# A change to a kernel

A Trainium2 kernel in raw Bass. Each change is traced through the code before it is run; then its result is given, and at the end why.

## The inputs

From the reference program:

~~~python
D_MODEL = 1024
BATCH = 1
SEQ = 256
DEPTH = 2
HEAD_DIM = 64
N_ATTN_HEADS = 8
N_KV_HEADS = 2
GQA_GROUP = N_ATTN_HEADS // N_KV_HEADS
ATTN_WIDTH = N_ATTN_HEADS * HEAD_DIM
KV_WIDTH = N_KV_HEADS * HEAD_DIM
ROPE_DIM = HEAD_DIM // 4
ROPE_THETA = 500000.0
DILATED_PATTERNS = ((128, 1), (512, 4), (2048, 16))
ATTN_BLOCK = 128
SSM_HEAD_DIM = 64
SSM_HEADS = 16
SSM_INNER = SSM_HEADS * SSM_HEAD_DIM
SSM_GROUPS = 2
D_STATE = 128
CONV_WIDTH = 4
CHUNK = 128
CONV_CH = SSM_INNER + 2 * SSM_GROUPS * D_STATE
MIX_WIDTH = ATTN_WIDTH + SSM_INNER
Q_END = ATTN_WIDTH
K_END = Q_END + KV_WIDTH
V_END = K_END + KV_WIDTH
Z_END = V_END + SSM_INNER
XBC_END = Z_END + CONV_CH
IN_PROJ = XBC_END + SSM_HEADS
FFN_HIDDEN = ((8 * D_MODEL + 3 * 256 - 1) // (3 * 256)) * 256
EPS = 1e-5
DEPTH_2 = 4
N_HEADS = D_MODEL // HEAD_DIM
D_FF = 2816
NORM_EPS = 1e-6
N_MIXERS = 3
REL_BUCKETS = 32
REL_MAX_DIST = 1024
QBLK = 128
A_KV_HEADS = 2
A_WINDOW = 128
B_KV_GROUPS = 4
CMP_LEN = 32
def setup_inputs(seed=0):
    out = dict(first_inputs(seed))
    for name, value in second_inputs(seed + 1).items():
        if name != "x":
            out[name + "_2"] = value
    return out
def setup_inputs(seed=0):
    import zlib
    import numpy as np
    out = dict(_drawn_inputs(seed))
    spreads = {}
    factors = {}
    for name, (base, spread) in spreads.items():
        noise = np.random.default_rng([zlib.crc32(name.encode()), seed]).standard_normal(out[name].shape)
        drawn = base * np.exp(spread * noise) if base else spread * noise
        out[name] = __import__('jax').numpy.asarray(drawn.astype(out[name].dtype))
    for name, factor in factors.items():
        out[name] = (out[name] * factor).astype(out[name].dtype)
    return out
~~~

## The kernel

This version passes the check below. Parts that the changes do not touch are left out, as marked.

~~~python
import math
from contextlib import ExitStack
import numpy as np
import concourse.bass as bass
from concourse import mybir
F32 = mybir.dt.float32
F32R = mybir.dt.float32r
I32 = mybir.dt.int32
ALU = mybir.AluOpType
ACT = mybir.ActivationFunctionType
AX_X = mybir.AxisListType.X
P = 128
SEQ = 256
NT = SEQ // P
# ... lines 15 to 30 left out
ROPE_DIM, ROPE_THETA = HD // 4, 500000.0
# ... lines 32 to 55 left out
def constants():
# ... lines 57 to 66 left out
    half = ROPE_DIM // 2
    for m in range(P):
        if m % HD < half:
            rot[m + half, m] = -1.0
        elif m % HD < ROPE_DIM:
            rot[m - half, m] = 1.0
# ... lines 73 to 83 left out
    put("invf", np.array([f[p % HD % half] if p % HD < ROPE_DIM else 0.0 for p in range(P)])[:, None])
# ... lines 85 to 98 left out
class Stage:
    def __init__(self, kind, block=0, layer=0, half=0, j=0):
        self.kind, self.block, self.layer, self.half, self.j = kind, block, layer, half, j
def plan_stages():
    st = []
    for l in range(2):
        st.append(Stage("hybrid", layer=l))
        st.append(Stage("ffn", block=1, layer=l, half=0))
    st.append(Stage("final"))
    for i in range(4):
        st.append(Stage("ffn", block=2, layer=i, half=0))
        st.append(Stage("ABCA"[i], layer=i, j=i // 3))
        st.append(Stage("ffn", block=2, layer=i, half=1))
# ... lines 112 to 123 left out
def build_block(nc, T, out, stages):
    a = b = units = pairs = proj = gains = dups = outs = pre = post = 0
    for k, s in enumerate(stages):
        s.k = k
        s.a0, s.b0, s.unit0, s.pair0, s.proj0 = a, b, units, pairs, proj
        s.gain0, s.dup0, s.out0, s.pre, s.post = gains, dups, outs, pre, post
        outs += s.kind != "final"
        pre += s.kind != "final"
        post += s.kind in ("A", "B", "C") or (s.kind == "ffn" and s.block == 2)
# ... lines 133 to 135 left out
        elif s.kind == "final":
# ... lines 137 to 144 left out
    with ctx:
        def sb(name, shape, dt=F32):
            return ctx.enter_context(nc.sbuf_tensor(name, shape, dt))
        def sem(name):
            return ctx.enter_context(nc.semaphore(name))
# ... lines 150 to 176 left out
        xn = ar(6144, 2048).rearrange("p (t d) -> p t d", t=NT)
        gain_b = ar(8192, 1024)
        bias = ar(0, 6144).rearrange("p (h c) -> p h c", h=NH)
        qT2 = ar(9216, 2048).rearrange("p (u t) -> p u t", u=8)
        kT2 = ar(11264, 2048).rearrange("p (u t) -> p u t", u=8)
        v2 = ar(13312, 2048).rearrange("p (t d) -> p t d", t=NT)
        probs = [ar(at, 768).rearrange("p (h c) -> p h c", h=2) for at in (15360, 16128, 6144)]
        probT = ar(16896, 1536).rearrange("p (b c) -> p b c", b=2)
        junk = ar(16896, 1024)
        diag = ar(17920, 256).rearrange("p (t c) -> p t c", t=NT)
        gs = ar(16384, 512).rearrange("p (b t) -> p b t", b=2)
        sg = ar(15360, 512).rearrange("p (b t) -> p b t", b=2)
        hh32 = ar(15872, 512).rearrange("p (b t) -> p b t", b=2)
        v2b = ar(13312, 1024).rearrange("p (t d) -> p t d", t=NT)
        w2dup = ar(14336, 512).rearrange("p (m e d) -> p m e d", m=2, e=2)
        kcd = ar(16384, 128).rearrange("p (g h n) -> p g h n", g=BG, h=2)
        vcb = ar(14912, 256).rearrange("p (g d) -> p g d", g=BG)
        gates = ar(15168, 96).rearrange("p (t c) -> p t c", t=NT)
        craw = ar(15360, 1024).rearrange("p (m u t) -> p m u t", m=2, u=2)
        zsh = ar(16896, 4 * 272).rearrange("p (g t) -> p g t", g=BG)
        zpos = [ar(6144, 1024), ar(7168, 1024)]
        hidt = ar(15360, 512).rearrange("p (m c) -> p m c", m=2)
        hidr = ar(7168, 1024)
        pc = ar(6144, 1024)
        pcT = ar(7168, 1024).rearrange("p (g t) -> p g t", g=BG)
        zsil = ar(0, 2048).rearrange("p (t d) -> p t d", t=NT)
        upad = ar(2048, CT * 260).rearrange("p (c t) -> p c t", c=CT)
        cos = ar(5168, 256)
        sin = ar(5424, 256)
        conv = ar(8192, CT * SEQ).rearrange("p (c t) -> p c t", c=CT)
        qT1 = ar(11264, 1024).rearrange("p (u t) -> p u t", u=4)
        kraw1 = ar(12288, 256)
        kT1 = ar(12544, 512).rearrange("p (u t) -> p u t", u=2)
        v1 = ar(13056, 256).rearrange("p (t d) -> p t d", t=NT)
        xs = ar(13312, 2048).rearrange("p (t d) -> p t d", t=NT)
        ropet = ar(15360, 1024).rearrange("p (a c) -> p a c", a=2)
        mTs = [ar(at, 2048).rearrange("p (h l) -> p h l", h=SSM_HEADS) for at in (2048, 8192)]
        cbT = ar(4096, 512).rearrange("p (c g l) -> p c g l", c=NT, g=SSM_GROUPS)
        btok = ar(4608, 256).rearrange("p (g n) -> p g n", g=SSM_GROUPS)
        xdt = ar(15360, 2048).rearrange("p (t d) -> p t d", t=NT)
        st0 = ar(17408, 1024)
        xdec = ar(11264, 1024)
        y = xn
        rows = ar(0, 512).rearrange("p (k c) -> p k c", k=4)
        posb = ar(512, 256)
        setup_const = ar(11264, CONST_COLS - KEPT_COLS)
        setup_t = ar(1024, 1536).rearrange("p (k c) -> p k c", k=6)
        bias_rev = ar(9216, 16 * 256).rearrange("p (h c) -> p h c", h=NH)
        bias_row = ar(15360, 384)
        ssx, rstdx, nrstdx, eps_y = sm(2), sm(2), sm(2), sm(2)
        ssy, rstdy = sm(4), sm(2)
        ms = sm(8)
        rstd = sm(8)
        mhalf = sm(8)
        ssg = sm(4)
        nmax = sm(8).rearrange("p (b c) -> p b c", b=2)
        den = sm(8).rearrange("p (b c) -> p b c", b=2)
        rden = sm(8).rearrange("p (b c) -> p b c", b=2)
        esink = sm(8).rearrange("p (b c) -> p b c", b=2)
        sarg = sm(8).rearrange("p (b c) -> p b c", b=2)
        sinks = sm(32).rearrange("p (j h) -> p j h", j=2)
        nsinks = sm(32).rearrange("p (j h) -> p j h", j=2)
        dtb, alog, dskip = (sm(32).rearrange("p (l h) -> p l h", l=2) for _ in range(3))
        apos = sm(32).rearrange("p (l h) -> p l h", l=2)
        shared = sm(288)
        dt_raw, dt_x, dt_u, dt_w, dt_ln, dt_e, dt_d, dt, da = (shared[:, 32 * i:32 * i + 32] for i in range(9))
        cs = sm(48)
        csd = sm(16)
        ecs1, dec0 = sm(16), sm(16)
        ones = sm(128)
        hid2, cmx, cden, gexp = shared[:, 0:128], shared[:, 128:160], shared[:, 160:192], shared[:, 192:288]
        rtab = sm(16)
        acc = ctx.enter_context(nc.psum_tensor("acc", [P, 4, 512], F32))
        gu = ctx.enter_context(nc.psum_tensor("gu", [P, 2, 512], F32))
        tp = ctx.enter_context(nc.psum_tensor("tp", [P, 2, 512], F32))
        accx = acc[:, :, :].rearrange("p (t h) n -> p t (h n)", t=NT)
        a_full = [sem("a_full0"), sem("a_full1")]
        b_full = [sem("b_full0"), sem("b_full1")]
        a_hi, a_lo, a_used = sem("a_hi"), sem("a_lo"), sem("a_used")
        b_hi, b_lo, b_used = sem("b_hi"), sem("b_lo"), sem("b_used")
        x_ready = [sem("x_ready0"), sem("x_ready1")]
        loaded, cols_ps, rows_ps = sem("loaded"), sem("cols_ps"), sem("rows_ps")
# ... lines 259 to 265 stand in the diff
        gain_full = sem("gain_full")
        proj_out = [sem("proj_out0"), sem("proj_out1")]
        k_dup = sem("k_dup")
        score_ready, soft_ready, exp_ready, rden_ready, prob_ready = sem("score_ready"), sem("soft_ready"), sem("exp_ready"), sem("rden_ready"), sem("prob_ready")
        pt_ready, pt_act, pt_dve = sem("pt_ready"), sem("pt_act"), sem("pt_dve")
        o_ready, o_hi, o_lo = sem("o_ready"), sem("o_hi"), sem("o_lo")
        rope_pe, rope_dve = sem("rope_pe"), sem("rope_dve")
        tap3, conved, silued = sem("tap3"), sem("conved"), sem("silued")
        x_turned, xs_act, xs_dve, bc_half, bc_out = sem("x_turned"), sem("xs_act"), sem("xs_dve"), sem("bc_half"), sem("bc_out")
        dt_neg, dt_exp, dt_one, dt_log, dt_done = sem("dt_neg"), sem("dt_exp"), sem("dt_one"), sem("dt_log"), sem("dt_done")
        cs_ps, cs_out, decays, xdec_ready = sem("cs_ps"), sem("cs_out"), sem("decays"), sem("xdec_ready")
        row_ps, seg_ready, seg_exp, m_ready = sem("row_ps"), sem("seg_ready"), sem("seg_exp"), sem("m_ready")
        state_ps, state_out, ydiag_ps, yoff_ps = sem("state_ps"), sem("state_out"), sem("ydiag_ps"), sem("yoff_ps")
        skip_ready, y_ready = sem("skip_ready"), sem("y_ready")
        zsh_clear, zsh_full, w2_full = sem("zsh_clear"), sem("zsh_full"), sem("w2_full")
        z_ready, z_hi, z_lo = sem("z_ready"), sem("z_hi"), sem("z_lo")
        cmp_hid, hid_turned, hid_out, hid_rep = sem("cmp_hid"), sem("hid_turned"), sem("hid_out"), sem("hid_rep")
        cmp_kv, ckv_out = sem("cmp_kv"), sem("ckv_out")
        cmp_s, cmp_sub, cmp_exp, cmp_p = sem("cmp_s"), sem("cmp_sub"), sem("cmp_exp"), sem("cmp_p")
        cmp_pt, cmp_pt_out = sem("cmp_pt"), sem("cmp_pt_out")
        flip_ready, flip_act, final_sq = sem("flip_ready"), sem("flip_act"), sem("final_sq")
        stored = sem("stored")
        scratch = nc.dram_tensor("bias_rows", (NH, 384), F32).ap()
        def slot_sources(s, i):
            w_in = {"hybrid": "w_in", "A": "a_w_in_2", "B": "b_w_in_2", "C": "c_w_in_2"}[s.kind]
            w_out = {"hybrid": "w_out", "A": "a_w_out_2", "B": "b_w_out_2", "C": "c_w_out_2"}[s.kind]
            l = s.layer if s.kind == "hybrid" else s.j if s.kind == "A" else 0
            n_proj = KINDS[s.kind][0]
            n_all = KINDS[s.kind][1]
            n_out = OUT_SLOTS[s.kind]
            if i < n_proj:
                c0, width = proj_columns(s, i)
                src = T[w_in][l].rearrange("(k p) n -> p k n", p=P)[:, :, c0:c0 + width]
                return [(k0, width, src[:, k0:k0 + 4, :]) for k0 in (0, 4)]
            if i < n_all - n_out:
                m, half = (i - n_proj) // 2, (i - n_proj) % 2
                src = T["b_cmp_w1_2"][0, m].rearrange("(k p) n -> p k n", p=P)[:, half * 8:half * 8 + 8, :]
                return [(k0, 256, src[:, k0:k0 + 4, :]) for k0 in (0, 4)]
            r = 2 * (i - (n_all - n_out))
            src = T[w_out][l].rearrange("(k p) n -> p k n", p=P)
            return [(4 * e, 256, src[:, r + e, :].rearrange("p (k n) -> p k n", k=4)) for e in range(2)]
        def proj_columns(s, i):
            if s.kind == "hybrid":
                kind, r = HY_SLOTS[i]
                first = {"q": 0, "kv": C_K, "xbc": C_XBC, "z": C_Z, "dt": C_DT}[kind]
                return first + 256 * r, SSM_HEADS if kind == "dt" else 256
            if s.kind == "B" and i == 10:
                return 2560, 48
            if s.kind == "B" and i < 6:
                return 256 * (4, 5, 0, 1, 2, 3)[i], 256
            if s.kind == "A":
                return 256 * (0, 4, 1, 2, 3)[i], 256
            return 256 * i, 256
        def slot_words(s, i):
            return proj_columns(s, i)[1] if i < KINDS[s.kind][0] else 256
        def a_view(buf, n):
            return buf[:, n % 2, :].rearrange("p (k n) -> p k n", k=8)
        def stage_slot(n):
            for s in stages:
                if s.kind != "final" and s.a0 <= n < s.a0 + (FT if s.kind == "ffn" else KINDS[s.kind][1]):
                    return s, n - s.a0
            return None, 0
        def hi_slot_a(act, n, width=256, par=None):
            par = n % 2 if par is None else par
            act.wait_ge(a_full[par], fills(n, par, 32))
            if not isinstance(n, int) or n >= 2:
                act.wait_ge(a_used, n - 1)
            nc.scalar.activation(a_view(hi_a, par)[:, :, 0:width], a_view(raw_a, par)[:, :, 0:width],
                                 ACT.Copy).then_inc(a_hi, 1)
        def fills(n, par, per):
            if isinstance(n, int):
                return per * (n // 2 + 1)
            return n * (per // 2) + (2 - par) * (per // 2)
        def lo_slot_a(dve, n, width=256, par=None):
            par = n % 2 if par is None else par
            dve.wait_ge(a_hi, n + 1)
            nc.vector.tensor_tensor(a_view(lo_a, par)[:, :, 0:width], a_view(raw_a, par)[:, :, 0:width],
                                    a_view(hi_a, par)[:, :, 0:width].bitcast(F32), ALU.subtract).then_inc(a_lo, 1)
        def hi_slot_b(act, m, par):
            act.wait_ge(b_full[par], fills(m, par, 16))
            if not isinstance(m, int) or m >= 2:
                act.wait_ge(b_used, m - 1)
            nc.scalar.activation(hi_b[:, par, :], raw_b[:, par, :], ACT.Copy).then_inc(b_hi, 1)
        def lo_slot_b(dve, m, par):
            dve.wait_ge(b_hi, m + 1)
            nc.vector.tensor_tensor(lo_b[:, par, :], raw_b[:, par, :], hi_b[:, par, :].bitcast(F32),
                                    ALU.subtract).then_inc(b_lo, 1)
        def ahead_a(split, eng, n):
            s, i = stage_slot(n)
            if s is not None:
                split(eng, n, 256 if s.kind == "ffn" else slot_words(s, i))
        turn_bank = acc[:, :, :].rearrange("p (t h) (k c) -> p t h k c", t=NT, k=4)
        turn_others = [gu[:, 0, :], gu[:, 1, :], tp[:, 0, :], tp[:, 1, :]]
        def turn_y_pe(pe, L):
            for tt in range(NT):
                pe.wait_ge(yn_ready, 2 * L + tt + 1)
                for kt in range(KT):
                    mm = nc.tensor.transpose(turn_others[kt // 2][:, (kt % 2) * 256 + tt * P:(kt % 2) * 256 + (tt + 1) * P],
                                             y[:, tt, kt * P:(kt + 1) * P], ident)
                    if tt and kt % 2:
                        mm.then_inc(yturned, 1)
        def turn_y_act(act, L, col):
            for q in range(4):
                act.wait_ge(yturned, 4 * L + q + 1)
                for e in range(2):
                    kt = 2 * q + e
                    ins = nc.scalar.activation(oT_hi[:, 4 + kt, :], turn_others[q][:, e * 256:(e + 1) * 256],
                                               ACT.Copy, scale=col(kt))
                ins.then_inc(yturn_hi, 1)
        def turn_y_dve(dve, L, col):
            for q in range(4):
                dve.wait_ge(yturn_hi, 4 * L + q + 1)
                for e in range(2):
                    kt = 2 * q + e
                    ins = nc.vector.scalar_tensor_tensor(oT_lo[:, 4 + kt, :], turn_others[q][:, e * 256:(e + 1) * 256],
                                                         col(kt), oT_hi[:, 4 + kt, :].bitcast(F32), ALU.mult, ALU.subtract)
                ins.then_inc(yturn_lo, 1)
        def col(k, r):
            return cols[:, k, r:r + 1]
        def pre_col(s):
            if s.kind == "hybrid":
                return lambda kt: col(1, 8 * s.layer + kt)
            if s.kind == "ffn" and s.block == 1:
                return lambda kt: col(1, 16 + 8 * s.layer + kt)
            which = 2 if s.kind != "ffn" else 4 * s.half
            r = (s.layer % 2) * 48 + which * 8
            return lambda kt: col(2 + s.layer // 2, r + kt)
        def eps_of(s):
            return EPS1 if s.kind == "hybrid" or (s.kind == "ffn" and s.block == 1) or s.kind == "final" else EPS2
        def post_gain(s):
            return T["norm_g_2"][s.layer, 3 if s.kind != "ffn" else 1 + 4 * s.half]
        def wait_x(eng, s, t, h):
            if s.k:
                eng.wait_ge(x_ready[t], 2 * (s.k - 1) + h + 1)
            elif t == 0 and h == 0:
                eng.wait_ge(loaded, 16 * LOADS)
                eng.wait_ge(setup_dve, 1)
        def keep_warm(n):
            for _ in range(n):
                nc.tensor.matmul(tp[:, 0, 0:P], ident, C("flip"), start=True, stop=True)
        def pre_pe(pe, s):
            if s.k and stages[s.k - 1].kind != "final":
                keep_warm(WARM_PRE)
            for t in range(NT):
                for h in range(2):
# ... lines 411 to 416 stand in the diff
        def pre_act(act, s):
            col = pre_col(s)
            for t in range(NT):
                for h in range(2):
                    act.wait_ge(turned, 4 * s.pre + 2 * t + h + 1)
                    if t == 0 and h == 0 and s.k == 0:
                        wait_x(act, s, 0, 0)
                    for kt in range(4 * h, 4 * h + 4):
                        ins = nc.scalar.activation(xT_hi[:, kt, t * P:(t + 1) * P], turn_bank[:, t, h, kt % 4, :],
                                                   ACT.Copy, scale=col(kt))
                    ins.then_inc(turn_hi, 1)
                square_x(act, s, t)
        def square_x(act, s, t):
            wait_x(act, s, t, 1)
            act.drain()
            nc.scalar.activation(junk, x[:, t, :], ACT.Square, scale=D ** -0.5, accum_out=ssx[:, t:t + 1]).then_inc(sq_act, 1)
        def by_t(v):
            return v.rearrange("p (t c) -> p t c", t=NT)
        def rows_act(act, s):
            act.wait_ge(rb_ps, s.pre + 1)
            nc.scalar.activation(rb, tp[:, 1, 0:256], ACT.Copy).then_inc(rb_ready, 1)
        def pre_dve(dve, s):
            col = pre_col(s)
            for h in range(2):
                dve.wait_ge(turn_hi, 4 * s.pre + 2 + h + 1)
                for kt in range(4 * h, 4 * h + 4):
                    ins = nc.vector.scalar_tensor_tensor(by_t(xT_lo[:, kt, :]), turn_bank[:, :, h, kt % 4, :],
                                                         col(kt), by_t(xT_hi[:, kt, :].bitcast(F32)), ALU.mult, ALU.subtract)
                ins.then_inc(turn_lo, 1)
            dve.wait_ge(rstdx_ready, 2 * s.pre + 2)
            if s.kind == "B":
                nc.vector.tensor_scalar(nrstdx, rstdx, -1.0, None, ALU.mult)
            for t in range(NT):
                ins = nc.vector.tensor_scalar(diag[:, t, :], ident, rstdx[:, t:t + 1], None, ALU.mult)
            ins.then_inc(diag_ready, 1)
            if s.kind == "ffn":
                lo_slot_b(dve, s.b0, 0)
            ahead_a(lo_slot_a, dve, s.a0 + 1)
        def rows_pe(pe, s):
            pe.wait_ge(diag_ready, s.pre + 1)
            for t in range(NT):
                mm = nc.tensor.matmul(tp[:, 1, t * P:(t + 1) * P], ones, diag[:, t, :], start=True, stop=True)
            mm.then_inc(rb_ps, 1)
        def added_norm(s):
            return not (s.kind == "hybrid" or (s.kind == "ffn" and s.block == 1))
        def wait_out(eng, s, t, c):
            if 2 * t + c < 3:
                eng.wait_ge(out_done, 3 * s.out0 + 2 * t + c + 1)
            elif s.kind == "ffn":
                eng.wait_ge(b_used, s.b0 + FT)
            else:
                eng.wait_ge(a_used, s.a0 + KINDS[s.kind][1])
        def post_act(act, s):
            if not added_norm(s):
                return
# ... lines 472 to 478 stand in the diff
        def post_dve(dve, s):
            def half(v, t, c):
                return v[:, t, c * 512:(c + 1) * 512]
            if not added_norm(s):
                for t in range(NT):
                    for c in range(2):
                        wait_out(dve, s, t, c)
                        if s.kind == "ffn":
                            ins = nc.vector.scalar_tensor_tensor(half(x, t, c), acc[:, 2 * t + c, :], rstdx[:, t:t + 1], half(x, t, c),
                                                                 ALU.mult, ALU.add)
                        else:
# ... lines 490 to 507 stand in the diff
                    if part == 2 and q == 1:
                        rows_pe(pe, s)
                    if part != 1:
                        pe.wait_ge((turn_hi, None, turn_lo)[part], (4 * s.pre + 2 + q + 1, None, 2 * s.pre + q + 1)[part])
                    for kt in range(4 * q, 4 * q + 4):
                        for e in range(2):
                            w = (w_lo if part == 1 else w_hi)[:, kt, e * P:(e + 1) * P]
                            mm = nc.tensor.matmul(bank[:, e * 256:(e + 1) * 256], w, (xT_lo if part == 2 else xT_hi)[:, kt, :],
                                                  start=(part == 0 and e == 0 and kt == 0), stop=(part == 2 and e == 1 and kt == KT - 1))
            return mm
        def ffn_in_pe(pe, s, n, m, pa, pm, first=False):
            pe.wait_ge(a_hi, n + 1)
            if not isinstance(m, int) or m >= 2:
                pe.wait_ge(hid_ready, m - 1)
            w_hi, w_lo = a_view(hi_a, pa), a_view(lo_a, pa)
            if first:
                pe.wait_ge(a_lo, n + 1)
                first_products(pe, s, gu[:, pm, :], w_hi, w_lo).then_inc(a_used, 1)
                return
            for e in range(2):
                o = gu[:, pm, e * 256:(e + 1) * 256]
                for kt in range(KT):
                    w = w_hi[:, kt, e * P:(e + 1) * P]
                    nc.tensor.matmul(o, w, xT_hi[:, kt, :], start=(kt == 0), stop=False)
                    nc.tensor.matmul(o, w, xT_lo[:, kt, :], start=False, stop=False)
                if e == 0:
                    pe.wait_ge(a_lo, n + 1)
                for kt in range(KT):
                    mm = nc.tensor.matmul(o, w_lo[:, kt, e * P:(e + 1) * P], xT_hi[:, kt, :], start=False, stop=(kt == KT - 1))
            mm.then_inc(a_used, 1)
        def down_pe(lhs_hi, lhs_lo, w_hi, w_lo, start, stop):
            for t in range(NT):
                for c in range(2):
                    for i, (l, w) in enumerate(((lhs_hi, w_hi), (lhs_hi, w_lo), (lhs_lo, w_hi))):
                        mm = nc.tensor.matmul(acc[:, 2 * t + c, :], l[:, t * P:(t + 1) * P], w[:, c * 512:(c + 1) * 512],
                                              start=(start and i == 0), stop=(stop and i == 2))
                    if stop and 2 * t + c < 3:
                        mm.then_inc(out_done, 1)
            return mm
        def ffn_out_pe(pe, m, pm, start=False, stop=False):
            pe.wait_ge(hid_lo, m + 1)
            pe.wait_ge(b_lo, m + 1)
            down_pe(h_hi[:, pm, :], h_lo[:, pm, :], hi_b[:, pm, :], lo_b[:, pm, :], start, stop).then_inc(b_used, 1)
        def ffn_pe(pe, s):
            pre_pe(pe, s)
            ffn_in_pe(pe, s, s.a0, s.b0, s.a0 % 2, 0, first=True)
            ffn_in_pe(pe, s, s.a0 + 1, s.b0 + 1, (s.a0 + 1) % 2, 1)
            ffn_out_pe(pe, s.b0, 0, start=True)
            with pe.Fori(1, FT // 2 - 1) as i:
                for e in range(2):
                    ffn_in_pe(pe, s, 2 * i + (s.a0 + e), 2 * i + (s.b0 + e), (s.a0 + e) % 2, e)
                    ffn_out_pe(pe, 2 * i + (s.b0 + e - 1), 1 - e)
            ffn_in_pe(pe, s, s.a0 + FT - 2, s.b0 + FT - 2, s.a0 % 2, 0)
            ffn_out_pe(pe, s.b0 + FT - 3, 1)
            ffn_in_pe(pe, s, s.a0 + FT - 1, s.b0 + FT - 1, (s.a0 + 1) % 2, 1)
            ffn_last_pe(pe, s)
        def ffn_last_pe(pe, s):
            def bank_pe(pm, t, c, stop):
                w = slice(c * 512, (c + 1) * 512)
                for i, (l, r) in enumerate(((h_hi, hi_b), (h_hi, lo_b), (h_lo, hi_b))):
                    mm = nc.tensor.matmul(acc[:, 2 * t + c, :], l[:, pm, t * P:(t + 1) * P], r[:, pm, w],
                                          start=False, stop=(stop and i == 2))
                return mm
            m = s.b0 + FT - 2
            pe.wait_ge(hid_lo, m + 1)
            pe.wait_ge(b_lo, m + 1)
            for t, c in ((0, 0), (0, 1), (1, 0)):
                bank_pe(0, t, c, False)
            pe.wait_ge(hid_lo, m + 2)
            pe.wait_ge(b_lo, m + 2)
            for c in range(2):
                bank_pe(1, 0, c, True).then_inc(out_done, 1)
            bank_pe(0, 1, 1, False).then_inc(b_used, 1)
            bank_pe(1, 1, 0, True).then_inc(out_done, 1)
            bank_pe(1, 1, 1, True).then_inc(b_used, 1)
        def ffn_tile_act(act, n, m, pa, pm, more_a, more_b):
            act.wait_ge(hid_scaled, m + 1)
            if not isinstance(m, int) or m >= 2:
                act.wait_ge(hid_ready, m - 1)
            nc.scalar.activation(sg[:, pm, :], gs[:, pm, :], ACT.Silu).then_inc(hid_gate, 1)
# ... lines 588 to 624 left out
        def ffn_dve(dve, s):
            pre_dve(dve, s)
            dve.wait_ge(rb_ready, s.pre + 1)
            ffn_tiles(dve, s, ffn_tile_dve)
            post_dve(dve, s)
        def ffn_sync(sp, s):
# ... lines 631 to 633 left out
            else:
                gate = up = T["ffn_w_in_2"][s.layer, s.half]
                down, up0 = T["ffn_w_out_2"][s.layer, s.half], FF
# ... lines 637 to 654 left out
        def load_gain(sp, s, row):
            for t in range(NT):
                sp.wait_ge(x_ready[t], 2 * (s.k - 1 if s.kind == "final" else s.k))
            sp.dma_start(gain_b, row.partition_broadcast(P)).then_inc(gain_full, 16)
# ... lines 659 to 741 left out
        def last_out_pe(s, n, r):
            for t in range(NT):
                for c in range(2):
                    for e in range(2):
# ... lines 746 to 749 left out
                        for i, (l, w) in enumerate(((l_hi, w_hi), (l_hi, w_lo), (l_lo, w_hi))):
                            mm = nc.tensor.matmul(acc[:, 2 * t + c, :], l, w, start=False, stop=(e == 1 and i == 2))
# ... lines 752 to 777 left out
        def scores_pe(pe, s, w):
# ... lines 779 to 783 left out
            for hh in range(2):
                r = slice(64 * hh, 64 * hh + 64)
                bank = acc[:, 2 * (g % 2) + hh, :]
# ... lines 787 to 883 left out
        def soft_dve(dve, s, k):
# ... lines 885 to 887 left out
            nc.vector.scalar_tensor_tensor(prob, acc[:, 2 * b:2 * b + 2, 0:384], HD ** -0.5, unit(s, k)[4],
# ... lines 889 to 1007 left out
        def ac_dve(dve, s):
            evac = evac_A if s.kind == "A" else evac_C
            pre_dve(dve, s)
            dve.wait_ge(rb_ready, s.pre + 1)
# ... lines 1012 to 1041 left out
        def b_pe(pe, s):
# ... lines 1043 to 1060 left out
            for m in range(2):
                pe.wait_ge(cmp_hid, m + 1)
                for e in range(2):
                    mm = nc.tensor.transpose(acc[:, m, 64 * e:64 * e + 64], hidt[0:64, m, e * P:(e + 1) * P], ident[0:64, 0:64])
# ... lines 1065 to 1097 left out
        def b_act(act, s):
# ... lines 1099 to 1125 left out
            nc.scalar.activation(hid2, acc[:, 0, 0:P], ACT.Copy).then_inc(hid_out, 1)
# ... lines 1127 to 1143 left out
        def b_dve(dve, s):
            pre_dve(dve, s)
            nc.vector.memset(kcd, 0.0)
            dve.wait_ge(rb_ready, s.pre + 1)
            nc.vector.memset(zsh, 0.0).then_inc(zsh_clear, 1)
            for i in range(11):
# ... lines 1150 to 1152 left out
                if i in (2, 4):
# ... lines 1154 to 1156 left out
                    for g in range(BG):
                        src = zsh[:, g, :].rearrange("p (n c) -> p c n", c=CMP_STRIDE)
                        for half in range(2):
                            pos = cols[:, 1, 48 + 16 * m + 8 * half:48 + 16 * m + 8 * half + 8].unsqueeze(2).broadcast_to([P, 8, 16])
                            ins = nc.vector.tensor_tensor(z4[:, 8 * half:8 * half + 8, g, :], src[:, 0:16:2, half:half + 16],
# ... lines 1162 to 1179 left out
            for e in range(2):
                for g in range(BG):
                    c = 64 * e + 16 * g
                    ins = nc.vector.tensor_copy(hr[:, e, g, :, 0:16], acc[:, 1, c:c + 16].unsqueeze(1).broadcast_to([P, 4, 16]))
# ... lines 1184 to 1257 left out
        def ssd_pe(pe, s):
# ... lines 1259 to 1264 left out
            def decay_rows(c):
                for q in range(4):
                    if c == 1:
                        pe.wait_ge(seg_ready, 8 * L + q + 1)
                    for e in range(4):
                        a = 16 * c + 4 * q + e
                        mm = nc.tensor.matmul(acc[:, q, e * P:(e + 1) * P], da[:, a:a + 1].broadcast_to([P, P]), C("triu"),
# ... lines 1272 to 1295 left out
            within_chunk(1, acc[:, 0:2, :])
# ... lines 1297 to 1357 left out
        def hybrid_dve(dve, s):
# ... lines 1359 to 1425 left out
            dve.wait_ge(rb_ready, s.pre + 1)
# ... lines 1427 to 1454 left out
            for c in range(NT):
                for q4 in range(4):
                    dve.wait_ge(row_ps, 8 * L + 4 * c + q4 + 1)
                    for e in range(4):
                        h = 4 * q4 + e
                        ins = nc.vector.scalar_tensor_tensor(mTs[c][:, h, :], acc[:, q4, e * P:(e + 1) * P],
# ... lines 1461 to 1471 left out
            for c in range(NT):
                dve.wait_ge(skip_ready, 2 * L + c + 1)
                dve.wait_ge(ydiag_ps, 2 * L + c + 1)
                banks = tp if c == 0 else acc[:, 0:2, :]
# ... lines 1476 to 1484 left out
            for c in range(NT):
                dve.wait_ge(rstd_ready, 2 * L + c + 1)
# ... lines 1487 to 1498 left out
        def pre_pool(pool, s):
            for t in range(NT):
                pool.wait_ge(sq_act, 2 * s.pre + t + 1)
                rsqrt_pool(pool, rstdx[:, t:t + 1], t, ssx[:, t:t + 1], eps_of(s)).then_inc(rstdx_ready, 1)
            if s.kind == "ffn" and added_norm(s):
                nc.gpsimd.tensor_scalar(eps_y, ssx, 4 * EPS2, 4 * EPS2 * EPS2, ALU.mult, ALU.add)
                pool.drain()
        def post_pool(pool, s):
            for t in range(NT):
                pool.wait_ge(post_sq, 4 * s.post + 2 * t + 2)
                rsqrt_pool(pool, rstdy[:, t:t + 1], 2 + t, ssy[:, 2 * t:2 * t + 1], eps_y[:, t:t + 1] if s.kind == "ffn" else EPS2,
                           ssy[:, 2 * t + 1:2 * t + 2]).then_inc(rstdy_ready, 1)
# ... lines 1511 to 1518 left out
        def flip_banks():
            return [acc[:, 0, :], acc[:, 1, :], acc[:, 2, :], acc[:, 3, :], gu[:, 0, :], gu[:, 1, :], tp[:, 0, :], tp[:, 1, :]]
# ... lines 1521 to 1544 left out
        def final_dve(dve, s):
# ... lines 1546 to 1550 left out
            dve.wait_ge(rstdf_ready, 1)
            for t in range(NT):
                for h in range(2):
                    c = slice(h * 512, (h + 1) * 512)
                    nc.vector.scalar_tensor_tensor(x[:, t, c], x[:, t, c], rstdy[:, t:t + 1], gain_b[:, c], ALU.mult, ALU.mult)\
# ... lines 1556 to 1620 left out
        def _(sp):
            for dst, src in setup_loads():
                sp.dma_start(dst, src).then_inc(loaded, 16)
            for s in stages:
                {"ffn": ffn_sync, "final": final_sync}.get(s.kind, mixer_sync)(sp, s)
            for t in range(NT):
                sp.wait_ge(x_ready[t], 2 * len(stages))
# ... lines 1628 to 1630 left out
        def _(pool):
            if any(s.kind == "final" for s in stages):
# ... lines 1633 to 1635 left out
            for s in stages:
                if s.kind == "final":
                    pool.wait_ge(final_sq, 2)
                    rsqrt_pool(pool, rstdy, 0, ssx, EPS1).then_inc(rstdf_ready, 1)
# ... lines 1640 to 1643 left out
                if s.kind == "hybrid":
                    skip_pool(pool, s)
                    for c in range(NT):
# ... lines 1647 to 1650 left out
                        nc.gpsimd.tensor_tensor(rstd[:, o], ms[:, o], mhalf[:, 0:2], ALU.pow).then_inc(rstd_ready, 1)
                if added_norm(s):
                    post_pool(pool, s)
        @block.scalar
        def _(act):
            setup_act_(act)
            for s in stages:
                {"ffn": ffn_act, "final": final_act, "hybrid": hybrid_act, "B": b_act}.get(s.kind, ac_act)(act, s)
        @block.vector
        def _(dve):
            setup_dve_(dve)
            for s in stages:
                {"ffn": ffn_dve, "final": final_dve, "hybrid": hybrid_dve, "B": b_dve}.get(s.kind, ac_dve)(dve, s)
        @block.tensor
        def _(pe):
            setup_pe(pe)
            for s in stages:
                {"ffn": ffn_pe, "final": final_pe, "hybrid": hybrid_pe, "B": b_pe}.get(s.kind, ac_pe)(pe, s)
# ... lines 1669 to 1682 left out
~~~

## The check

Each version is built for the chip and then run in the instruction-level simulator with its race detector on. The run must end, and the outputs must be finite and agree with the reference within bounds. A version can fail by a data race, a semaphore race, a deadlock, NaN or inf, wrong values, a read of memory that it has not written, or a refusal by the build. The simulator fills memory that was never written with NaN and refuses most reads of bytes that still belong to an earlier tile.

## Change 1, to the kernel above

~~~diff
--- before.py
+++ after.py
@@ -259,7 +259,7 @@
         angles, setup_dve, setup_act, bias_row_ready = sem("angles"), sem("setup_dve"), sem("setup_act"), sem("bias_row_ready")
         scratch_out, scratch_in = sem("scratch_out"), sem("scratch_in")
         out_done, post_sq = sem("out_done"), sem("post_sq")
-        sq_act, diag_ready, rb_ps, rb_ready, rstd_ready, rstdx_ready, rstdy_ready, rstdf_ready = sem("sq_act"), sem("diag_ready"), sem("rb_ps"), sem("rb_ready"), sem("rstd_ready"), sem("rstdx_ready"), sem("rstdy_ready"), sem("rstdf_ready")
+        sq_act, diag_ready, rb_ps, rb_ready, rstd_ready, rstdx_ready, y_scaled, rstdy_ready, rstdf_ready = sem("sq_act"), sem("diag_ready"), sem("rb_ps"), sem("rb_ready"), sem("rstd_ready"), sem("rstdx_ready"), sem("y_scaled"), sem("rstdy_ready"), sem("rstdf_ready")
         ssm_sq, yn_ready, yturned, yturn_hi, yturn_lo = sem("ssm_sq"), sem("yn_ready"), sem("yturned"), sem("yturn_hi"), sem("yturn_lo")
         turned, turn_hi, turn_lo = sem("turned"), sem("turn_hi"), sem("turn_lo")
         hid_scaled, hid_gate, hid_ready, hid_hi, hid_lo = sem("hid_scaled"), sem("hid_gate"), sem("hid_ready"), sem("hid_hi"), sem("hid_lo")
@@ -411,6 +411,8 @@
                     wait_x(pe, s, t, h)
                     if s.k == 0 and t == 0 and h == 0:
                         pe.wait_ge(bias_row_ready, 1)
+                    if s.k and stages[s.k - 1].kind != "final" and added_norm(stages[s.k - 1]):
+                        pe.wait_ge(post_sq, 4 * stages[s.k - 1].post + 2 * t + h + 1)
                     for kt in range(4 * h, 4 * h + 4):
                         mm = nc.tensor.transpose(turn_bank[:, t, h, kt % 4, :], x[:, t, kt * P:(kt + 1) * P], ident)
                     mm.then_inc(turned, 1)
@@ -472,7 +474,7 @@
             scale = D ** -0.5 * (2 if s.kind == "ffn" else 1)
             for t in range(NT):
                 for c in range(2):
-                    wait_out(act, s, t, c)
+                    act.wait_ge(y_scaled, 4 * s.post + 2 * t + c + 1)
                     nc.scalar.activation(junk[:, c * 512:(c + 1) * 512], acc[:, 2 * t + c, :], ACT.Square, scale=scale,
                                          accum_out=ssy[:, 2 * t + c:2 * t + c + 1]).then_inc(post_sq, 1)
                 act.drain()
@@ -490,18 +492,22 @@
                             ins = nc.vector.tensor_tensor(half(x, t, c), acc[:, 2 * t + c, :], half(x, t, c), ALU.add)
                         ins.then_inc(x_ready[t], 1)
                 return
-            e = 4 * s.post
             dve.wait_ge(gain_full, 16 * (s.gain0 + 1))
-            for t in range(NT):
-                dve.wait_ge(post_sq, e + 2 * t + 1)
-                nc.vector.tensor_tensor(half(xn, t, 0), acc[:, 2 * t, :], gain_b[:, 0:512], ALU.mult)
-                dve.wait_ge(post_sq, e + 2 * t + 2)
-                nc.vector.tensor_tensor(half(xn, t, 1), acc[:, 2 * t + 1, :], gain_b[:, 512:1024], ALU.mult)
+            def scale_y(t):
+                for c in range(2):
+                    wait_out(dve, s, t, c)
+                    nc.vector.tensor_tensor(half(xn, t, c), acc[:, 2 * t + c, :], gain_b[:, c * 512:(c + 1) * 512], ALU.mult)\
+                        .then_inc(y_scaled, 1)
+            def update_x(t):
                 dve.wait_ge(rstdy_ready, 2 * s.post + t + 1)
-                dve.drain()
                 for c in range(2):
                     nc.vector.scalar_tensor_tensor(half(x, t, c), half(xn, t, c), rstdy[:, t:t + 1], half(x, t, c),
                                                    ALU.mult, ALU.add).then_inc(x_ready[t], 1)
+            scale_y(0)
+            scale_y(1)
+            dve.drain()
+            update_x(0)
+            update_x(1)
         def first_products(pe, s, bank, w_hi, w_lo):
             for part in range(3):
                 for q in range(2):
~~~

### Trace

1. The hunks, in order.
 - Semaphores: `y_scaled` is added.
 - `pre_pe`: when the previous stage has an added norm and is not final, PE also waits `post_sq >= 4*post + 2t + h + 1` before it writes `turn_bank[:, t, h]`.
 - `post_act`: `wait_out(act, ...)` is replaced by `y_scaled >= 4*s.post + 2t + c + 1` before the Square of `acc` bank 2t+c.
 - `post_dve`: the `post_sq` waits go. `scale_y(0)` and `scale_y(1)` wait `wait_out`, write `xn` from `acc` times `gain_b`, and raise `y_scaled`. One `dve.drain()` follows, then `update_x(0)` and `update_x(1)` with the `rstdy_ready` wait.

2. New name and count. `y_scaled` is created before its users. The printed semaphore lists, with the lines in the diff, come to about 110, and the hardware has 256 per core. No memory is added. The `tensor_tensor` has one PSUM input (`acc`) and one SBUF input (`gain_b`), as before, and its output is fp32 SBUF.

3. Counts of `y_scaled`. DVE adds one for each (t, c), so four per added-norm stage. `s.post` is stored before `post +=` and rises for A, B, C and ffn block 2. `added_norm` excludes hybrid and ffn block 1; the final stage is served by its own functions. In the first such stage, post=0, ACT waits 1, 2, 3, 4. In a middle one, post=5, it waits 21..24. In the last, post=11 (four layers of three stages), it waits 45..48, and DVE reaches 48. Only DVE increments and every wait is a lower bound, so no foreign increment can meet one.

4. Does DVE read a finished bank? `wait_out` gives `out_done >= 3*out0 + 1, +2, +3` for banks 0, 1 and 2, and `b_used >= b0+FT` or `a_used >= a0 + all` for bank 3. In `ffn_last_pe` the `out_done` increments sit on the stopping matmuls of banks 0, 1 and 2, and the final `b_used` on bank 3's. The earlier `b_used` increment, on `bank_pe(0, 1, 1, False)`, gives only b0+FT-1. While DVE reads bank 0, PE may write 1, 2 or 3: different banks, no collision. The mixer's increments stand in left-out lines, but `wait_out` itself is unchanged; only the engine that calls it changes.

5. Can ACT and DVE meet in one PSUM bank? The Trainium skill's PSUM page counts read against read in the same bank and quadrant as a collision. `.then_inc(y_scaled, 1)` is attached to the DVE multiply, so it fires at completion, and ACT squares bank 2t+c only after that. DVE has by then moved to a later bank. On (0,0): DVE reads bank 0 and raises 1, ACT reads bank 0 while DVE reads bank 1. `update_x` touches no PSUM. The pair stays apart on every trip.

6. Can PE overwrite a bank still being squared? `turn_bank[:, t, h]` is bank 2t+h. The explicit new wait is on the Square of that very bank: for t=1, h=0, `post_sq >= 4*post+3`. It is also implied, since `x_ready[t]` follows `rstdy_ready`, which follows `post_sq >= 4*post + 2t + 2`. DVE's reads of all four banks finish before the drain, hence before any `x_ready` of this stage. `keep_warm` precedes these waits but writes `tp` bank 0 only, not `acc`. The `kind != "final"` test keeps the stage after final from indexing a stage with no `post_sq` of its own.

7. Read after write of `xn` on DVE. The DRAIN inserted per op is no visibility fence according to the Trainium skill's VectorE page, so a wait or an explicit drain is needed. `dve.drain()` stands after all four `xn` writes and before the first read in `update_x`. `rstdy` arrives later, through `rstdy_ready`, from Pool. Moving the drain ahead of that wait loses nothing, because nothing DVE writes between them is read afterwards. Both `update_x` halves touch disjoint columns of `x`.

8. `xn` is now written before `post_sq`. What else lives in 6144..8191? `probs[2]` (6144..6911), `zpos`, `hidr`, `pc`, `pcT`, and the hybrid stages' `y`. Those feed PE products ahead of the last slot of the output projection. `out_done` is raised by PE matmuls behind them, and MATMULs complete in program order. Is an ACT access there left open now that DVE no longer waits on ACT's Square? ACT's writes there are operands PE must have waited for, so `out_done` carries that order. Some of those producer lines are left out; the printed part gives no counterexample.

9. ACT lost `wait_out`. Its other effect was protecting `junk` (16896..17919), which overlaps `probT` and `zsh`. `y_scaled` follows DVE's own wait on `out_done`, so PE reads of `probT` remain ordered before the Square. For bank 3 the `a_used` or `b_used` wait passes through DVE likewise. `hi_slot_a` and `hi_slot_b` wait on those semaphores themselves. The retained `act.drain()` separates the t=0 and t=1 rewrites of `junk`.

10. Cycle check. Previously ACT ran `post_act` without DVE; now ACT waits DVE, DVE waits PE and `gain_full`. In `scale_y` DVE waits for nothing from ACT's post part; only `update_x` waits for Pool, which waits for `post_sq`, and by then all four `y_scaled` increments are issued. So DVE scale, ACT square, Pool rsqrt, DVE update, PE transpose is a chain. Could DVE be stuck earlier in `lo_slot_a` or `lo_slot_b`, whose ACT half stands after `post_act`? In the printed code `ffn_dve` runs `ffn_tiles` and then `post_dve`, and the next `ahead_a` is in the next `pre_dve`. ACT's matching calls are in left-out lines, so that place cannot be fully seen. `load_gain` waits only earlier `x_ready` values (2*s.k), which do not depend on this stage's post part.

11. Reuse across stages. `gain_b` is read by DVE before the drain, and the next load waits for `x_ready` of this stage, raised afterwards. Pool's next write of `rstdy` needs the next stage's `post_sq`, behind the next `y_scaled`, behind DVE's completed updates through `x_ready` and PE. `ssy` is rewritten only behind the same chain. The arithmetic is unchanged: the gain still multiplies raw `acc`, and the square still reads raw `acc`.

12. Weighing. No fault was found. The riskiest new access is DVE's early read of `acc` beside ACT's Square; `act.wait_ge(y_scaled, 4 * s.post + 2 * t + c + 1)` closes it. The remaining doubt is a cycle through ACT lines not printed. The forecast is a pass.

Verdict before the run: it passes the check (chance of passing: 91 in 100).

### Result

The version passed the check. It also gave the right result on a Trainium2 chip.

## Why change 1 passed

A near version deadlocked:

~~~text
DeadlockException: Deadlock detected!
simulate(): machine quiescent with 34 timeline(s) still parked — deadlock:
  core 0 I-10302: parked on SemWait { wait: SyncWait { sync_type: semaphore, id: 122, ant_name: Some("post_sq"), wait_mode: sem_ge_imm, wait_value: Some(1), wait_reg: None }, receive_overhead_ns: 29 }
  core 0 I-1161: parked on SemWait { wait: SyncWait { sync_type: semaphore, id: 123, ant_name: Some("sq_act"), wait_mode: sem_ge_imm, wait_value: Some(9), wait_reg: None }, receive_overhead_ns: 35 }
[cut]
~~~

From that version to this one:

~~~diff
--- before.py
+++ after.py
@@ -412,5 +412,5 @@
                     if s.k == 0 and t == 0 and h == 0:
                         pe.wait_ge(bias_row_ready, 1)
-                    if s.k and added_norm(stages[s.k - 1]):
+                    if s.k and stages[s.k - 1].kind != "final" and added_norm(stages[s.k - 1]):
                         pe.wait_ge(post_sq, 4 * stages[s.k - 1].post + 2 * t + h + 1)
                     for kt in range(4 * h, 4 * h + 4):
~~~

The change could most easily have broken at PE's new wait in `pre_pe`. `added_norm` is true for a `"final"` stage, because it excludes only hybrid and ffn block 1. The final stage (k = 4) has `post` = 0 and does not raise `post` in the plan. It also takes `final_act`, not the `post_act` shown in the diff.

In the near version, stage 5 (the first block 2 ffn) therefore makes PE wait `post_sq >= 4*0 + 0 + 0 + 1`, that is 1, before its first transpose. Stage 5's own `post_act` raises `post_sq` first, and that depends on these transposes: `turned`, `pre_act`, `sq_act`, the products, `y_scaled`. The wait depends on itself.

The message shows `post_sq` parked at 1, likely PE in this wait. It also shows `sq_act` parked at 9, likely Pool in `pre_pool`: 2*4 + 0 + 1 with `pre` = 4.

The test `stages[s.k - 1].kind != "final"` removes that wait. After any other added-norm stage, the previous stage's `post_act` supplies the value. This rule comes from the code; the message and the pass agree with it.

The other risk is ACT and DVE reading one PSUM bank together. ACT's wait on `y_scaled`, an increment attached to DVE's multiply, orders them. The PSUM page counts read against read as a collision. No run of this change without that wait is shown.

The trace in hindsight. The forecast was right. Step 6 decided it: it names the `kind != "final"` test and says that the final stage has no `post_sq` of its own. It stops short of the value: `post` is 0, so the wait would be for 1, which only the waiting stage's own later work supplies.

The count of about 110 semaphores recounts to 111 printed, `y_scaled` included. The last `y_scaled` value is 4*11 + 4 = 48, as stated.

Steps 8 and 10 leaned on left-out lines, as did the mixer part of step 4. The pass settles the cycle doubt of step 10 for the simulator, and the correct chip result agrees for that run. Step 8's claim that PE must have waited for ACT's writes remains an inference from unseen lines.

To carry over. When a stage gains a wait on a counter of the previous stage, evaluate the guard and the value for every kind of predecessor, and check that this predecessor, not the waiting stage itself, raises the counter to it.
